# A change to a kernel

A Trainium2 kernel in raw Bass for eight cores. Each change is traced through the code before it is run; then its result is given, and at the end why.

## The inputs

From the reference program:

~~~python
D_MODEL = 1024
BATCH = 1
SEQ = 512
DEPTH = 1
MEM_LEN = 256
N_BRANCH = 3
CONV_WIDTH = D_MODEL // 2
CONV_TAPS = 3
SSM_WIDTH = D_MODEL // 2
SSM_GROUP = 16
SSM_GROUPS = SSM_WIDTH // SSM_GROUP
SSM_STATE = 64
XATTN_HEADS = 4
XATTN_HEAD_DIM = 128
XATTN_WIDTH = XATTN_HEADS * XATTN_HEAD_DIM
D_FF = 4 * D_MODEL
GATE_COLS = N_BRANCH * D_MODEL
IN_COLS = GATE_COLS + 3 * CONV_WIDTH + SSM_WIDTH + XATTN_WIDTH
ALPHA = (2.0 * DEPTH) ** 0.25
BETA = (8.0 * DEPTH) ** -0.25
LN_EPS = 1e-5
DT_MIN = 1e-3
DT_MAX = 1e-1
kernel_name = "hybrid_gated_conv_s5_xattn_deepnorm"
~~~

The reference program's inputs, by name, type and shape, before any split over the cores:

~~~text
x: float32 [1, 512, 1024]
mem: float32 [1, 256, 1024]
w_in: float32 [1, 1024, 5632]
b_gate: float32 [1, 3072]
conv_w: float32 [1, 3, 512]
w_conv_out: float32 [1, 512, 1024]
ssm_lam_re: float32 [1, 32, 64]
ssm_lam_im: float32 [1, 32, 64]
ssm_log_dt: float32 [1, 32]
ssm_b_re: float32 [1, 32, 64, 16]
ssm_b_im: float32 [1, 32, 64, 16]
ssm_c_re: float32 [1, 32, 16, 64]
ssm_c_im: float32 [1, 32, 16, 64]
ssm_d: float32 [1, 512]
w_glu: float32 [1, 512, 2048]
w_kv: float32 [1, 1024, 1024]
w_xattn_out: float32 [1, 512, 1024]
w_out: float32 [1, 1024, 1024]
ln1_g: float32 [1, 1024]
ln1_b: float32 [1, 1024]
w_up: float32 [1, 1024, 4096]
b_up: float32 [1, 4096]
w_down: float32 [1, 4096, 1024]
b_down: float32 [1, 1024]
ln2_g: float32 [1, 1024]
ln2_b: float32 [1, 1024]
~~~

## The kernel

This version passes the check below. Parts that the changes do not touch are left out, as marked.

~~~python
import math
from collections import namedtuple
from contextlib import ExitStack
import numpy as np
import concourse.bass as bass
from concourse import mybir
F32 = mybir.dt.float32
F32R = mybir.dt.float32r
I32 = mybir.dt.int32
ALU = mybir.AluOpType
ACT = mybir.ActivationFunctionType
AX = mybir.AxisListType
CORES = 8
P = 128
S, D, M = 512, 1024, 256
OWN = S // CORES
PREFIX = S - OWN
HALF = D // 2
KD = D // P
CW = D // 2
CB = CW // P
HEADS = CB
MT = M // P
GCH, NST = 16, 64
PAIRS = CW // GCH // 2
BP = PAIRS // CB
CHUNK = P
CHUNKS = S // CHUNK
LAST0 = 3 * CHUNK
OWN0 = PREFIX
D_FF = 4 * D
FP = D_FF // D
ALPHA = 2.0 ** 0.25
EPS = 1e-5
SCALE = float(P) ** -0.5
GATE_COLS = 3 * D
CONV_COL, U_COL, Q_COL = GATE_COLS, GATE_COLS + 3 * CW, GATE_COLS + 4 * CW
UNIT = 2048
SLOTS = 10
PARTS = [("x0", 1), ("u0", 1), ("x1", 1), ("u1", 1), ("ch", 4), ("g0", 4), ("g1", 4), ("bq", 4), ("mem", 1), ("kv", 4),
         ("g2", 4), ("conv", 2), ("xo", 2), ("glub", 2), ("glua", 2), ("out", 4), ("up", 4 * FP), ("down", 4 * FP)]
FIRST = {}
N_UNITS = 0
# ... lines 44 to 46 left out
U_ROOM, MEM_ROOM, KV_ROOM = SLOTS, SLOTS + 1, SLOTS + 3
ROOMS = {FIRST["glub"]: U_ROOM, FIRST["glua"]: MEM_ROOM, FIRST["glua"] + 1: MEM_ROOM + 1, FIRST["up"] + 4: KV_ROOM}
N_PLACES = SLOTS + len(ROOMS)
PLACE = []
# ... lines 51 to 54 left out
HALF_UNIT = UNIT // 2
SPLIT_BUFS = 3
SPLIT_UNITS = [FIRST["u1"]] + [FIRST["ch"] + i for i in range(4)] + [FIRST["kv"] + i for i in range(4)]
N_DVE_HALVES = 2 * 5
BU_AT = 4
DIRECT = [n for n in range(N_UNITS) if n not in SPLIT_UNITS + [FIRST["x0"], FIRST["x1"], FIRST["mem"]]]
def used(n):
    return DIRECT.index(n) + 1
def half_of(name, kt):
    if name == "u1":
        return kt // 2
    return 2 * SPLIT_UNITS.index(FIRST[name]) + kt
LAM_RE, LAM_IM, LOG_DT = 0, PAIRS, 2 * PAIRS
B_RE = 3 * PAIRS
B_IM = B_RE + PAIRS * GCH
D_SKIP = B_IM + PAIRS * GCH
TAPS = D_SKIP + CB
B_UP = TAPS + 3 * CB
IDENT = B_UP + D_FF // P
STEPS = IDENT + P
N_PARAMS = STEPS + CHUNK
B_DOWN, LN_ROWS = 6, 8
BIAS_ROWS = 16
UNREAD = {ACT.Exp: 41, ACT.Gelu_apprx_tanh: 42, ACT.Sigmoid: 43, ACT.Sqrt: 44}
MAGIC = 1.5 * 2.0 ** 23
LOG2E = 1.0 / math.log(2.0)
LN2_HI, LN2_LO = 0.693359375, math.log(2.0) - 0.693359375
TWO_PI_1 = 6.28125
TWO_PI_2 = round((2 * math.pi - TWO_PI_1) * 2 ** 19) / 2.0 ** 19
TWO_PI_3 = 2 * math.pi - TWO_PI_1 - TWO_PI_2
ANGLE_MAX = 1.0e5
TURN = 2 * 3.1415925
DT, MAG, ANG, TURNS, T1, T2, T3, T4, KR, KI, RDEN, A128R, A128I, A64R, A64I = range(15)
SIN, COS = range(2)
SEMAPHORES = """
    rates_in params_in c_in bias_in
    unit_used half_used hi_ready lo_ready kv_lo u0_hi u0_lo x_hi x_lo xo_ready mem_hi mem_lo
    u_out k_out k_T kT_out v_out bt_done bt_out uo_T uo_out e_done e_out m_done m_read acc_used
    c_out cz_ready cz_T conv_read z_ready bq_out bq_T bqT_out bu_done bu_read
    gates_out scores_done neg_max exps_done probs_ready probs_T pT_out o_done o_out
    states_ready y_done y_ready ys_ready gb_out merged m_T mT_out
    gain_done gain_out ln_stats ln_mixed var_ready sd_ready x1_ready x1_T x1T_out
    hpre_ready h_T relu_act h_ready result_ready
    angles sines bd_ready powers_ready mag_ready zeros_ready quarter_ready alpha_ready mixers_ready c_ready
    dve_chain pool_chain
""".split()
def build(nc, xu_in, xT_in, mem_in, units_in, params_in, c_in, bias_in, out):
    with ExitStack() as stack:
        def sbuf(name, *dims, dt=F32):
            return stack.enter_context(nc.sbuf_tensor(name, [P, *dims], dt))
        def two_turns(first, then, n):
            with nc.sbuf_tensor(first, [P, n], F32R) as parts:
                pass
            return parts, sbuf(then, n)
        def part(region, at, *dims):
            n = int(np.prod(dims))
            flat = region[:, at:at + n]
            if len(dims) == 1:
                return flat
            names = "abcd"[:len(dims)]
            return flat.rearrange(f"p ({' '.join(names)}) -> p {' '.join(names)}", **dict(zip(names[1:], dims[1:])))
        KS = KD // 2
        W1 = PAIRS * (OWN + 1)
        N_DECAYS = 4 * W1
# ... lines 119 to 126 left out
        params = sbuf("params", N_PARAMS)
        biases = sbuf("biases", HALF)
        xo = sbuf("xo", KD, OWN)
        bd_room = sbuf("bd_room", 2 * PAIRS * 2 * GCH)
# ... lines 131 to 138 left out
        small = sbuf("small", 64)
        alpha_I = sbuf("alpha_I", P)
        ps = stack.enter_context(nc.psum_tensor("ps", [P, 8, 512], F32))
        xh, xl = (part(x_parts, i * KS * S, KS, S) for i in range(2))
        x3h, x3l = (part(x_parts, 2 * KS * S + i * KS * P, KS, P) for i in range(2))
        E = [part(x_room, c * PAIRS * CHUNK, PAIRS, CHUNK) for c in range(2)]
# ... lines 145 to 152 left out
        u0_parts = w_hi[SPLIT_BUFS - 1], w_lo[SPLIT_BUFS - 1]
        late = iter(np.cumsum([0, 4 * HALF, 2 * M, 2 * MT * P, HEADS * OWN, CB * OWN, 2 * CW // 2, 2 * CW, 2 * HALF]))
        gains = part(split_room, next(late), 4, HALF)
        probs = part(split_room, next(late), 2, M)
        pT = part(split_room, next(late), 2 * MT, P)
# ... lines 158 to 160 left out
        C = part(split_room, next(late), 2, PAIRS, 2 * GCH)
        sg23 = part(split_room, next(late), 2, HALF)
        sg = [sg01[:, 0, :], sg01[:, 1, :], sg23[:, 0, :], sg23[:, 1, :]]
        u = part(u_room, 0, CHUNKS, CW)
# ... lines 165 to 169 left out
        turn_r, turn_i, run_r = (part(powers, i * W1, PAIRS, OWN + 1) for i in range(3))
        mm = part(powers, 0, 3, HALF)
        mT, x1, res = (part(powers, (3 + i) * HALF, HALF) for i in range(3))
        tmp64, kT = part(bu_room, 0, PAIRS, OWN), part(bu_room, PAIRS * OWN, HEADS, M)
        angle = [part(x_room, 2 * KS * (S + P), PAIRS, CHUNK), pw[1]]
        late_phases = [part(kv_room, c * PAIRS * (CHUNK - OWN - 1), PAIRS, CHUNK - OWN - 1) for c in range(2)]
        phase_r, phase_i = (phases[:, c, :, 1:] for c in (COS, SIN))
        Bd = part(bd_room, 0, 2, PAIRS, 2 * GCH).rearrange("p c q (g e) -> p c q g e", g=2)
        bq_rows, bqT = (part(bd_room, i * CW, CW) for i in range(2))
        BT = part(bu_room, 0, 2, CB, P)
        b_tmp = part(bu_room, 0, 4, PAIRS, GCH)
        uOwn = part(uo_room, 0, CW)
        cy = part(uo_room, 0, 2, CB, OWN)
        c_rows, cz_rows = (part(bu_room, 2 * CB * P + i * CW, CW) for i in range(2))
        ident, steps = (params[:, c:c + P] for c in (IDENT, STEPS))
        avg, diff = mixers[:, 0, :], mixers[:, 1, :]
        nmax, rmax, rsum, rinv = (small[:, 2 * i:2 * i + 2] for i in range(4))
        bn6, mv, mix = small[:, 8:14], small[:, 14:16], small[:, 16:19]
        ve, sd, ry, rt = (small[:, 20 + i:21 + i] for i in range(4))
        eps = small[:, 24:26]
        quarter = small[:, 26:28]
        s = namedtuple("Semaphores", SEMAPHORES)(*[stack.enter_context(nc.semaphore(n)) for n in SEMAPHORES])
        def several(name, n):
            return [stack.enter_context(nc.semaphore(f"{name}{i}")) for i in range(n)]
        unit_in, first_in = several("unit_in", N_PLACES), several("first_in", 2)
        last_in, out_in = several("last_in", 5), several("out_in", 2)
        U_BANK, C_BANK, H_BANK, CZ_BANK, UO_BANK, BT_BANK = 0, 4, 5, 4, 0, (0, 1)
        E_BANK, M_BANK, BU_BANK, B_BANK, Q_BANK, BQT_BANK = (0, 1), (2, 4), 2, 6, 7, 0
        K_BANK, V_BANK, KT_BANK, S_BANK, PT_BANK, O_BANK = (1, 6), (7, 0), (1, 7), 0, 7, 0
        GATE_BANK, YA_BANK, Y_BANK, YC_BANK, GA_BANK, GB_BANK = (6, 5, 5), 2, 3, 4, 5, 1
        MT_BANK, OUT_BANK, GAIN_BANK, LN_BANK, X1T_BANK = 7, 6, (0, 3, 4, 0), (7, 1), 5
        UP_BANK, HT_BANK, DOWN_BANK = (0, 1, 3, 6), ((7, 5), (4, 0)), 2
        def bank(i):
            return ps[:, i, :]
        def states_of(first, n):
            return ps[:, first:first + 2, :].rearrange("p a n -> p (a n)").rearrange("p (q n) -> p q n", n=n)[:, 0:PAIRS, :]
        def bu_of(c):
            return ps[:, BU_BANK:BU_BANK + BP, c * CB * OWN:(c + 1) * CB * OWN].rearrange("p a (b t) -> p b a t", t=OWN)
        def by_pair(a):
            return a.rearrange("p (b a) t -> p b a t", a=BP)
        def raw_half(n, i):
            return places[PLACE[n]][:, i * HALF_UNIT:(i + 1) * HALF_UNIT]
        def first_x(i):
            return places[i][:, 0:HALF_UNIT].rearrange("p (t n) -> p t n", n=S)
        def first_w(i):
            return places[i][:, HALF_UNIT:UNIT]
        def first_x_cols(cols):
            return ring[:, 0:2, 0:HALF_UNIT].rearrange("p a (t n) -> p a t n", n=S)[:, :, :, cols]
        def by_load(a):
            return a.rearrange("p (a t) n -> p a t n", a=2)
        def raw_kts(n, cols):
            return places[PLACE[n]].rearrange("p (t n) -> p t n", n=cols)
        def landed(engine, n):
            if n in (FIRST["x0"], FIRST["u0"]):
                engine.wait_ge(first_in[0], 16)
                engine.wait_ge(first_in[1], 16)
            else:
                engine.wait_ge(unit_in[PLACE[n]], 16 * PLACE[2:n + 1].count(PLACE[n]))
        block = stack.enter_context(nc.Block())
        @block.tensor
        def _(pe):
            def unit(n):
                landed(pe, n)
                return places[PLACE[n]]
            def transpose(dst, src):
                return pe.transpose(dst, src, ident)
            def own_x(kt):
                return xo[:, kt, :]
            def mm3(dst, lhs, rhs, start, stop):
                pe.matmul(dst, lhs[0], rhs[0], start=start, stop=False)
                pe.matmul(dst, lhs[0], rhs[1], start=False, stop=False)
                return pe.matmul(dst, lhs[1], rhs[0], start=False, stop=stop)
            def split_half(i):
                if i < N_DVE_HALVES:
                    pe.wait_ge(s.lo_ready, i + 1)
                else:
                    pe.wait_ge(s.kv_lo, i - N_DVE_HALVES + 1)
                return w_hi[i % SPLIT_BUFS], w_lo[i % SPLIT_BUFS]
            def cut(parts, at):
                return [a[:, at] for a in parts]
            def halves(b, rows, w, start, stop):
                for h in range(2):
                    last = pe.matmul(ps[h * OWN:(h + 1) * OWN, b, :], rows, w[:, h * HALF:(h + 1) * HALF], start=start, stop=stop)
                return last
            def add_rows(b, row, start, stop):
                for h in range(2):
                    last = pe.matmul(ps[h * OWN:(h + 1) * OWN, b, :], ident[:, row + h:row + h + 1].broadcast_to([P, OWN]), biases[:],
                                     start=start, stop=stop)
                return last
            def stream(name, b, rows, kts, first=0, bias=None, start=True, end=True):
                if bias is not None:
                    add_rows(b, bias, True, False)
                for kt in range(kts):
                    n = FIRST[name] + first + kt // 2
                    if n == N_UNITS - 1 and kt % 2:
                        for i in range(2):
                            pe.wait_ge(last_in[3 + i], 16)
                            cols = slice(i * HALF // 2, (i + 1) * HALF // 2)
                            w = raw_half(n, 1)[:, i * HALF:(i + 1) * HALF]
                            for h in range(2):
                                last = pe.matmul(ps[h * OWN:(h + 1) * OWN, b, cols], rows(kt), w[:, h * HALF // 2:(h + 1) * HALF // 2],
                                                 start=False, stop=i == 1)
                        last.then_inc(s.unit_used, 1)
                        return last
                    if n >= N_UNITS - 2:
                        pe.wait_ge(last_in[kt - kts + 4], 16)
                        w = raw_half(n, kt % 2)
                    else:
                        w = unit(n)[:, (kt % 2) * D:(kt % 2 + 1) * D]
                    last = halves(b, rows(kt), w, kt == 0 and start and bias is None, kt == kts - 1 and end)
                    if kt % 2:
                        last.then_inc(s.unit_used, 1)
                return last
            pe.wait_ge(first_in[0], 16)
            for kt in range(KS // 2):
                x_rows = first_x(0)[:, kt, :]
                w = first_w(0)[:, kt * CW:(kt + 1) * CW]
                for a in range(CHUNKS):
                    pe.matmul(bank(U_BANK + a), x_rows[:, a * P:(a + 1) * P], w, start=kt == 0, stop=False)
            pe.wait_ge(s.x_lo, 1)
            pe.wait_ge(s.u0_lo, 1)
            for kt in range(KS // 2):
                for a in range(CHUNKS):
                    last = mm3(bank(U_BANK + a), (x0h[:, kt, a * P:(a + 1) * P], x0l[:, kt, a * P:(a + 1) * P]),
                               cut(u0_parts, slice(kt * CW, (kt + 1) * CW)), False, False)
            last.then_inc(s.unit_used, 1)
            for kt in range(KS):
                if kt % 2 == 0:
                    pe.wait_ge(s.x_lo, kt // 2 + 2)
                    w = split_half(half_of("u1", kt))
                for a in range(CHUNKS):
                    last = mm3(bank(U_BANK + a), (xh[:, kt, a * P:(a + 1) * P], xl[:, kt, a * P:(a + 1) * P]),
                               cut(w, slice(kt % 2 * CW, (kt % 2 + 1) * CW)), False, kt == KS - 1)
                if kt % 2:
                    last.then_inc(s.half_used, 1)
# ... lines 305 to 348 left out
            for kt in range(KD):
# ... lines 350 to 355 left out
                if kt % 2:
                    last.then_inc(s.unit_used, 1)
            pe.wait_ge(s.bq_out, 2)
            pe.wait_ge(s.bt_out, 2)
# ... lines 360 to 407 left out
            def read_out(first, end):
                for q in range(first, end):
                    b, at = divmod(q, BP)
                    dst = ps[at * 2 * GCH:(at + 1) * 2 * GCH, Y_BANK, b * OWN:(b + 1) * OWN]
                    pe.matmul(dst, C[:, 0, q, :], state_r[:, q, :], start=True, stop=False)
                    last = pe.matmul(dst, C[:, 1, q, :], state_i[:, q, :], start=False, stop=True)
                return last
# ... lines 415 to 429 left out
            def gain_rows(i):
                add_rows(GAIN_BANK[i], LN_ROWS + 2 * i, True, True).then_inc(s.gain_done, 1)
            for i in range(2):
                gain_rows(i)
            pe.wait_ge(s.merged, 1)
            for i in range(4):
                last = transpose(ps[:, MT_BANK, i * P:(i + 1) * P], mm[:, 0, i * P:(i + 1) * P])
            last.then_inc(s.m_T, 1)
            gain_rows(2)
            pe.wait_ge(s.mT_out, 1)
            pe.wait_ge(s.alpha_ready, 1)
            def tile_of(rows, kt):
                h, nb = divmod(kt, 4)
                return rows[:, nb * P + h * OWN:nb * P + (h + 1) * OWN]
            stream("out", OUT_BANK, lambda kt: tile_of(mT, kt), 2, end=False)
            for kt in range(KD):
                h, j = divmod(kt, KD // 2)
                pe.matmul(ps[h * OWN:(h + 1) * OWN, OUT_BANK, j * P:(j + 1) * P], own_x(kt), alpha_I[:], start=False, stop=False)
            stream("out", OUT_BANK, lambda kt: tile_of(mT, kt + 2), KD - 2, first=1, start=False)
            add_rows(DOWN_BANK, B_DOWN, True, False)
            def mix_stats(n):
                pe.wait_ge(s.mixers_ready, 3)
                pe.matmul(ps[:, LN_BANK[n], 0:2], avg, eps, start=True, stop=False)
                pe.wait_ge(s.ln_stats, n + 1)
                pe.matmul(ps[:, LN_BANK[n], 0:2], avg, mv, start=False, stop=True)
                pe.matmul(ps[:, LN_BANK[n], 2:3], diff, mv[:, 0:1], start=True, stop=True).then_inc(s.ln_mixed, 1)
            mix_stats(0)
            pe.wait_ge(s.gain_out, 1)
            gain_rows(3)
            for i in range(4):
                pe.wait_ge(s.x1_ready, i // 2 + 1)
                last = transpose(ps[:, X1T_BANK, i * P:(i + 1) * P], x1[:, i * P:(i + 1) * P])
            last.then_inc(s.x1_T, 1)
            pe.matmul(bank(DOWN_BANK), alpha_I[:], x1, start=False, stop=False)
            pe.wait_ge(s.x1T_out, 1)
            pe.wait_ge(s.gain_out, 4)
            def turn_up(p):
                pe.wait_ge(s.hpre_ready, p + 1)
                if p >= 2:
                    pe.wait_ge(s.h_ready, p - 1)
                for i in range(4):
                    last = transpose(ps[:, HT_BANK[p % 2][i // 2], (i % 2) * P:(i % 2 + 1) * P], hpre[:, p % 2, i * P:(i + 1) * P])
                last.then_inc(s.h_T, 1)
            def up(p):
                stream("up", UP_BANK[p], lambda kt: tile_of(x1T, kt), KD, first=4 * p)
            def down(p):
                pe.wait_ge(s.h_ready, p + 1)
                return stream("down", DOWN_BANK, lambda kt: tile_of(hT[:, p], kt), KD, first=4 * p, start=False, end=p == FP - 1)
            up(0)
            for p in range(1, FP):
# ... lines 480 to 487 left out
        def _(sp):
            def freed(n):
                if n in DIRECT:
                    sp.wait_ge(s.unit_used, used(n))
                if n in SPLIT_UNITS:
                    i = 2 * (SPLIT_UNITS.index(n) + 1)
                    sp.wait_ge(s.lo_ready if i <= N_DVE_HALVES else s.kv_lo, i if i <= N_DVE_HALVES else i - N_DVE_HALVES)
                if n in (FIRST["x0"], FIRST["u0"]):
                    sp.wait_ge(s.unit_used, used(FIRST["u0"]))
                if n in (FIRST["x0"], FIRST["u0"], FIRST["x1"]):
                    sp.wait_ge(s.xo_ready, 2)
                    sp.wait_ge(s.x_lo, 4)
# ... lines 500 to 505 left out
            for n in range(2, N_UNITS):
# ... lines 507 to 522 left out
                if n >= N_UNITS - 2:
                    cuts = (0, D, 2 * D) if n == N_UNITS - 2 else (0, D, D + HALF, 2 * D)
                    for i in range(len(cuts) - 1):
                        at = slice(cuts[i], cuts[i + 1])
                        sp.dma_start(places[PLACE[n]][:, at], src[:, at]).then_inc(last_in[i + 2 * (n - N_UNITS + 2)], 16)
                else:
                    sp.dma_start(places[PLACE[n]], src).then_inc(unit_in[PLACE[n]], 16)
                if n == FIRST["u1"]:
                    sp.dma_start(params[:, B_RE:], params_in[:, B_RE:]).then_inc(s.params_in, 16)
            for i in range(2):
                sp.wait_ge(s.result_ready, i + 1)
                half = slice(i * HALF // 2, (i + 1) * HALF // 2)
                sp.dma_start(out[:, half], res[:, half]).then_inc(out_in[i], 16)
            for i in range(2):
                sp.wait_ge(out_in[i], 16)
        @block.gpsimd
        def _(pool):
            links = [0]
            def link(ins):
                ins.then_inc(s.pool_chain, 1)
                links[0] += 1
                pool.wait_ge(s.pool_chain, links[0])
            pool.memset(quarter[:, SIN:SIN + 1], 0.0).then_inc(s.quarter_ready, 1)
            pool.memset(quarter[:, COS:COS + 1], TURN / 4).then_inc(s.quarter_ready, 1)
            pool.memset(biases[:], 0.0).then_inc(s.zeros_ready, 1)
            pool.memset(bd_room[:], 0.0).then_inc(s.bd_ready, 1)
            pool.wait_ge(s.bd_ready, 1)
            pool.memset(u[OWN:P, CHUNKS - 1, :], 0.0).then_inc(s.bd_ready, 1)
            pool.wait_ge(s.bd_ready, 2)
            pool.wait_ge(s.u0_hi, 1)
            pool.tensor_tensor(u0_parts[1], first_w(1), u0_parts[0].bitcast(F32), ALU.subtract).then_inc(s.u0_lo, 1)
            landed(pool, FIRST["x0"])
            pool.tensor_copy(by_load(xo[:, 0:KS, :]), first_x_cols(slice(OWN0, S))).then_inc(s.xo_ready, 1)
            landed(pool, FIRST["x1"])
            pool.tensor_copy(xo[:, KS:KD, :], raw_kts(FIRST["x1"], S)[:, :, OWN0:]).then_inc(s.xo_ready, 1)
            pool.wait_ge(s.params_in, 16)
            pool.tensor_scalar(alpha_I[:], ident, ALPHA, None, ALU.mult).then_inc(s.alpha_ready, 1)
            pool.wait_ge(s.m_done, 1)
            link(pool.tensor_copy(mags, sm[:, MAG, :].unsqueeze(2).broadcast_to([P, PAIRS, OWN + 1])))
# ... lines 562 to 572 left out
            link(pool.tensor_scalar(avg, avg, 0.5, None, ALU.mult))
            pool.tensor_tensor(diff, ident, avg, ALU.subtract).then_inc(s.mixers_ready, 1)
            pool.memset(eps[:, 0:1], 0.0).then_inc(s.mixers_ready, 1)
            pool.memset(eps[:, 1:2], EPS).then_inc(s.mixers_ready, 1)
        @block.scalar
        def _(act):
            act.wait_ge(s.zeros_ready, 1)
            act.dma_start(biases[0:BIAS_ROWS], bias_in).then_inc(s.bias_in, 16)
            def copy(dst, src, done):
                act.activation(dst, src, ACT.Copy).then_inc(done, 1)
            def load_table(func):
                unread = UNREAD[func]
                act.activation(small[:, unread:unread + 1], ident[:, 0:1], func)
            def split_hi(first, end):
                for i in range(first, end):
                    n = SPLIT_UNITS[i // 2]
                    if i % 2 == 0:
                        landed(act, n)
                    if i >= SPLIT_BUFS:
                        act.wait_ge(s.half_used, i - SPLIT_BUFS + 1)
                    copy(w_hi[i % SPLIT_BUFS], raw_half(n, i % 2), s.hi_ready)
# ... lines 594 to 602 left out
            copy(by_load(x3h), first_x_cols(slice(LAST0, S)), s.x_hi)
            act.wait_ge(s.unit_used, used(FIRST["u0"]))
            split_hi(2, N_DVE_HALVES)
            act.wait_ge(s.half_used, half_of("u1", KS - 1) + 1)
# ... lines 607 to 614 left out
            for i, (c, turns) in enumerate(((SIN, TURN), (COS, -TURN))):
                act.wait_ge(s.angles, i + 1)
                act.activation(phases[:, c], angle[c][:, :, 0:OWN + 1], ACT.Sin, bias=quarter[:, c:c + 1], scale=turns).then_inc(s.sines, 1)
                act.activation(late_phases[c], angle[c][:, :, OWN + 1:], ACT.Sin, bias=quarter[:, c:c + 1], scale=turns).then_inc(s.sines, 1)
            def gate(g):
                act.wait_ge(s.unit_used, used(FIRST[f"g{g}"] + 3))
                act.activation(sg[g], bank(GATE_BANK[g]), ACT.Sigmoid).then_inc(s.gates_out, 1)
            gate(0)
            gate(1)
# ... lines 624 to 627 left out
            for c in range(2):
                act.wait_ge(s.bt_done, c + 1)
                copy(BT[:, c].rearrange("p b n -> p (b n)"), bank(BT_BANK[c]), s.bt_out)
            act.wait_ge(s.unit_used, used(FIRST["bq"] + 3))
            copy(bq_rows[:, 0:CW // 2], ps[:, B_BANK, 0:CW // 2], s.bq_out)
            copy(bq_rows[:, CW // 2:CW], ps[:, Q_BANK, 0:CW // 2], s.bq_out)
            split_hi(N_DVE_HALVES, N_DVE_HALVES + 1)
            act.wait_ge(s.bq_T, 1)
            copy(bqT, bank(BQT_BANK), s.bqT_out)
            split_hi(N_DVE_HALVES + 1, N_DVE_HALVES + SPLIT_BUFS)
            split_hi(N_DVE_HALVES + SPLIT_BUFS, 2 * len(SPLIT_UNITS))
            act.wait_ge(s.half_used, 2 * len(SPLIT_UNITS))
            act.dma_start(c_in_rows, c_in).then_inc(s.c_in, 16)
            for mt in range(MT):
                copy(k_rows[:, mt, :], bank(K_BANK[mt]), s.k_out)
            for mt in range(MT):
                copy(v[:, mt, :], bank(V_BANK[mt]), s.v_out)
            act.wait_ge(s.k_T, 1)
            for i in range(2):
                copy(kT[:, 2 * i:2 * i + 2, :].rearrange("p h m -> p (h m)"), bank(KT_BANK[i]), s.kT_out)
            act.wait_ge(s.params_in, 16)
            load_table(ACT.Exp)
            act.wait_ge(s.neg_max, 1)
            for nb in range(2):
                act.activation(probs[:, nb, :], ps[:, S_BANK, nb * M:(nb + 1) * M], ACT.Exp, bias=nmax[:, nb:nb + 1], scale=SCALE,
                               accum_out=rsum[:, nb:nb + 1]).then_inc(s.exps_done, 1)
            gate(2)
            act.wait_ge(s.probs_T, 1)
            copy(pT.rearrange("p a n -> p (a n)"), bank(PT_BANK), s.pT_out)
            act.wait_ge(s.o_done, 1)
            copy(oT.rearrange("p h t -> p (h t)"), ps[:, O_BANK, 0:HEADS * OWN], s.o_out)
            load_table(ACT.Gelu_apprx_tanh)
            act.wait_ge(s.y_ready, CB)
            act.activation(ysT, cy[:, 0], ACT.Gelu_apprx_tanh).then_inc(s.ys_ready, 1)
            load_table(ACT.Sigmoid)
            act.wait_ge(s.unit_used, used(FIRST["glub"] + 1))
            act.activation(sg[3], bank(GB_BANK), ACT.Sigmoid).then_inc(s.gb_out, 1)
            def gain_copy(i):
                act.wait_ge(s.gain_done, i + 1)
                copy(gains[:, i, :], bank(GAIN_BANK[i]), s.gain_out)
            gain_copy(0)
            gain_copy(1)
            act.wait_ge(s.m_T, 1)
            copy(mT, bank(MT_BANK), s.mT_out)
            load_table(ACT.Sqrt)
            gain_copy(2)
            def sqrt_var(n):
                act.wait_ge(s.var_ready, n + 1)
                act.activation(sd, ve, ACT.Sqrt).then_inc(s.sd_ready, 1)
            sqrt_var(0)
            gain_copy(3)
            act.wait_ge(s.x1_T, 1)
            copy(x1T, bank(X1T_BANK), s.x1T_out)
            def copy_up(p):
                act.wait_ge(s.unit_used, used(FIRST["up"] + 4 * p + 3))
                if p >= 2:
                    act.wait_ge(s.h_T, p - 1)
                copy(hpre[:, p % 2, :], bank(UP_BANK[p]), s.hpre_ready)
            def relu_up(p):
                act.wait_ge(s.h_T, p + 1)
                if p:
                    act.wait_ge(s.h_ready, p)
                for nb in range(2):
                    for h in range(2):
                        at = nb * P + h * OWN
                        c = B_UP + p * KD + 4 * h + nb
                        act.activation(relu[:, at:at + OWN], ps[:, HT_BANK[p % 2][0], at:at + OWN], ACT.Relu,
                                       bias=params[:, c:c + 1]).then_inc(s.relu_act, 1)
            copy_up(0)
# ... lines 697 to 702 left out
        def _(dve):
            links = [0]
            def link(ins):
                ins.then_inc(s.dve_chain, 1)
                links[0] += 1
                dve.wait_ge(s.dve_chain, links[0])
            def tt(dst, a, b, op):
                link(dve.tensor_tensor(dst, a, b, op))
            def sv(i):
                return sm[:, i, :]
            def vexp(dst, src):
                c, n, r, bits = sv(T1), sv(T2), sv(T3), smi[:]
                link(dve.tensor_scalar(c, src, -104.0, 89.0, ALU.max, ALU.min))
# ... lines 716 to 727 left out
            dve.wait_ge(s.x_hi, 1)
            dve.tensor_tensor(x0l, first_x(1), x0h.bitcast(F32), ALU.subtract).then_inc(s.x_lo, 1)
            dve.wait_ge(s.rates_in, 16)
            vexp(sv(DT), ld)
# ... lines 732 to 737 left out
            link(dve.tensor_scalar(sv(TURNS), sv(ANG), 1.0 / (2 * math.pi), None, ALU.mult))
            def split_lo(first, end, done=s.lo_ready):
                for i in range(first, end):
                    dve.wait_ge(s.hi_ready, i + 1)
                    dve.tensor_tensor(w_lo[i % SPLIT_BUFS], raw_half(SPLIT_UNITS[i // 2], i % 2), w_hi[i % SPLIT_BUFS].bitcast(F32),
                                      ALU.subtract).then_inc(done, 1)
            def split_kv(first, end):
                split_lo(N_DVE_HALVES + first, N_DVE_HALVES + end, s.kv_lo)
            for i in range(2):
                dve.wait_ge(s.x_hi, i + 2)
                dve.tensor_tensor(xl[:, 2 * i:2 * i + 2, :], raw_kts(FIRST["x1"], S)[:, 2 * i:2 * i + 2, :],
                                  xh[:, 2 * i:2 * i + 2, :].bitcast(F32), ALU.subtract).then_inc(s.x_lo, 1)
                split_lo(i, i + 1)
            dve.wait_ge(s.x_hi, 4)
            dve.tensor_tensor(by_load(x3l), first_x_cols(slice(LAST0, S)), by_load(x3h.bitcast(F32)), ALU.subtract).then_inc(s.x_lo, 1)
            dve.wait_ge(s.params_in, 16)
            table = [P, PAIRS, CHUNK]
# ... lines 755 to 757 left out
            split_lo(2, 3)
            dve.tensor_tensor(angle[SIN], angle[SIN], angle[COS], ALU.subtract).then_inc(s.angles, 1)
            dve.wait_ge(s.angles, 1)
            dve.scalar_tensor_tensor(angle[COS], angle[SIN], -1.0, angle[SIN], ALU.mult, ALU.max).then_inc(s.angles, 1)
            split_lo(3, N_DVE_HALVES)
            dve.wait_ge(s.c_out, 1)
            dve.tensor_tensor(cz_rows, c_rows, bank(H_BANK), ALU.mult).then_inc(s.cz_ready, 1)
            tt(sv(T4), lr, sv(DT), ALU.mult)
            vexp(sv(MAG), sv(T4))
# ... lines 767 to 774 left out
            for c, out_c in ((SIN, 1), (COS, 0)):
                link(dve.tensor_tensor(pw[out_c][:, :, 0:OWN + 1], pw[0][:, :, 0:OWN + 1], phases[:, c], ALU.mult))
                link(dve.tensor_tensor(pw[out_c][:, :, OWN + 1:], pw[0][:, :, OWN + 1:], late_phases[c], ALU.mult))
            dve.memset(small[:, 40:41], 0.0).then_inc(s.powers_ready, 1)
            dve.wait_ge(s.cz_T, 1)
            czT = bank(CZ_BANK).rearrange("p (b t) -> p b t", t=P)
# ... lines 781 to 827 left out
            def split_mem():
                landed(dve, FIRST["mem"])
                dve.wait_ge(s.half_used, half_of("ch", KD - 1) + 1)
                for i in range(2):
                    at = slice(i * KS, (i + 1) * KS)
                    dve.tensor_copy(mem_h[:, at, :], raw_kts(FIRST["mem"], M)[:, at, :]).then_inc(s.mem_hi, 1)
                for i in range(2):
                    dve.wait_ge(s.mem_hi, i + 1)
                    at = slice(i * KS, (i + 1) * KS)
                    dve.tensor_tensor(mem_l[:, at, :], raw_kts(FIRST["mem"], M)[:, at, :], mem_h[:, at, :].bitcast(F32),
                                      ALU.subtract).then_inc(s.mem_lo, 1)
            dve.wait_ge(s.m_done, 1)
            mr, mi = (states_of(M_BANK[c], CHUNKS * GCH).rearrange("p q (a c) -> p q a c", c=GCH) for c in range(2))
# ... lines 841 to 882 left out
            def flat(a):
                return a.rearrange("p q t -> p (q t)")
# ... lines 885 to 891 left out
            tt(tr, ri, phase_r, ALU.mult)
            dve.tensor_tensor(state_r, state_r, tmp64, ALU.subtract)
            dve.scalar_tensor_tensor(state_i, ti, -1.0, tr, ALU.mult, ALU.subtract).then_inc(s.states_ready, 1)
            dve.wait_ge(s.scores_done, 1)
            link(dve.tensor_reduce(rmax, bank(S_BANK).rearrange("p (a m) -> p a m", m=M), axis=AX.X, op=ALU.max))
            dve.tensor_scalar(nmax, rmax, -SCALE, None, ALU.mult).then_inc(s.neg_max, 1)
            dve.wait_ge(s.exps_done, 2)
# ... lines 899 to 903 left out
                dve.scalar_tensor_tensor(cy[:, 0, b, :], uT[:, b, :], params[:, D_SKIP + b:D_SKIP + b + 1],
                                         ps[:, Y_BANK, b * OWN:(b + 1) * OWN], ALU.mult, ALU.add).then_inc(s.y_ready, 1)
            m0, m1, m2 = (mm[:, i, :] for i in range(3))
            dve.wait_ge(s.unit_used, used(FIRST["conv"] + 1))
            dve.wait_ge(s.gates_out, 3)
            dve.wait_ge(s.y_done, 1)
            tt(m0, bank(YA_BANK), sg[0], ALU.mult)
            dve.wait_ge(s.unit_used, used(FIRST["xo"] + 1))
            tt(m1, bank(YC_BANK), sg[2], ALU.mult)
            tt(m0, m0, m1, ALU.add)
            dve.wait_ge(s.gb_out, 1)
            tt(m1, sg[1], sg[3], ALU.mult)
            dve.wait_ge(s.unit_used, used(FIRST["glua"] + 1))
            tt(m2, bank(GA_BANK), m1, ALU.mult)
            dve.tensor_tensor(m0, m0, m2, ALU.add).then_inc(s.merged, 1)
            def norm(n, row, gain, dst, done, pieces):
                link(dve.bn_stats(bn6, row))
                dve.bn_aggr(mv, bn6).then_inc(s.ln_stats, 1)
                dve.wait_ge(s.ln_mixed, n + 1)
                link(dve.tensor_copy(mix, ps[:, LN_BANK[n], 0:3]))
                dve.scalar_tensor_tensor(ve, mix[:, 2:3], mix[:, 2:3], mix[:, 1:2], ALU.mult, ALU.add).then_inc(s.var_ready, 1)
                link(dve.scalar_tensor_tensor(dst, row, mix[:, 0:1], gains[:, gain, :], ALU.subtract, ALU.mult))
                dve.wait_ge(s.var_ready, n + 1)
                dve.wait_ge(s.sd_ready, n + 1)
                link(dve.reciprocal(ry, sd))
                link(dve.scalar_tensor_tensor(rt, ry, ry, ve, ALU.mult, ALU.mult))
                link(dve.tensor_scalar(rt, rt, -0.5, 1.5, ALU.mult, ALU.add))
                tt(ry, ry, rt, ALU.mult)
                for i in range(pieces):
                    at = slice(i * HALF // pieces, (i + 1) * HALF // pieces)
                    dve.scalar_tensor_tensor(dst[:, at], dst[:, at], ry, gains[:, gain + 1, at], ALU.mult, ALU.add).then_inc(done, 1)
            dve.wait_ge(s.unit_used, used(FIRST["out"] + 3))
            dve.wait_ge(s.gain_out, 2)
            norm(0, bank(OUT_BANK), 0, x1, s.x1_ready, 2)
            for p in range(FP):
                dve.wait_ge(s.h_T, p + 1)
                if p:
                    dve.wait_ge(s.h_ready, p)
                for nb in range(2):
                    for h in range(2):
                        at = nb * P + h * OWN
                        c = B_UP + p * KD + 4 * h + 2 + nb
                        link(dve.tensor_scalar(relu[:, 2 * P + at:2 * P + at + OWN], ps[:, HT_BANK[p % 2][1], at:at + OWN],
                                               params[:, c:c + 1], 0.0, ALU.add, ALU.max))
                dve.wait_ge(s.relu_act, 4 * (p + 1))
                dve.tensor_tensor(hT[:, p, :], relu, relu, ALU.mult).then_inc(s.h_ready, 1)
            dve.wait_ge(s.unit_used, used(N_UNITS - 1))
            norm(1, bank(DOWN_BANK), 2, res, s.result_ready, 2)
def layout(x, mem, w_in, b_gate, conv_w, w_conv_out, ssm_lam_re, ssm_lam_im, ssm_log_dt, ssm_b_re, ssm_b_im, ssm_c_re,
           ssm_c_im, ssm_d, w_glu, w_kv, w_xattn_out, w_out, ln1_g, ln1_b, w_up, b_up, w_down, b_down, ln2_g, ln2_b):
    def k_units(w, per, cols):
        return w.reshape(-1, per, P, cols).transpose(0, 2, 1, 3).reshape(-1, P, UNIT)
    win = w_in[0]
    ch = win[:, CONV_COL + CW:CONV_COL + 3 * CW]
    bq = np.concatenate([win[:, CONV_COL:CONV_COL + CW], win[:, Q_COL:Q_COL + CW]], axis=1)
    gates = [win[:, g * D:(g + 1) * D] for g in range(3)]
    wide = [ch, gates[0], gates[1], bq, w_kv[0], gates[2], w_conv_out[0], w_xattn_out[0], w_glu[0][:, D:2 * D], w_glu[0][:, 0:D],
            w_out[0]] + [w_up[0][:, p * D:(p + 1) * D] for p in range(FP)] + [w_down[0]]
    units = np.concatenate([k_units(win[:, U_COL:U_COL + CW], UNIT // CW, CW)] + [k_units(w, UNIT // D, D) for w in wide])
    last = units[-1, :, D:].reshape(P, 2, 2, HALF // 2).transpose(0, 2, 1, 3).reshape(P, D)
    units = np.concatenate([units[:-1], np.concatenate([units[-1:, :, :D], last[None]], axis=2)])
    def states(a):
        return a.reshape(PAIRS, 2, NST, -1).transpose(1, 2, 0, 3).reshape(P, -1)
    log_dt = np.broadcast_to(ssm_log_dt[0].reshape(2 * PAIRS, 1), (2 * PAIRS, NST))
    ssm = np.concatenate([states(a) for a in (ssm_lam_re[0], ssm_lam_im[0], log_dt, ssm_b_re[0], ssm_b_im[0])], axis=1)
    c_rows = np.stack([w[0].reshape(PAIRS, 2, GCH, NST).transpose(1, 3, 0, 2) for w in (ssm_c_re, ssm_c_im)], axis=2)
    vec = np.concatenate([ssm_d[0].reshape(CB, P).T, conv_w[0].reshape(3 * CB, P).T, b_up[0].reshape(D_FF // P, P).T], axis=1)
    params = np.concatenate([ssm, vec, np.eye(P), np.tile(np.arange(CHUNK), (P, 1))], axis=1).astype(np.float32)
    bias = np.concatenate([a[0].reshape(-1, HALF) for a in (b_gate, b_down, ln1_g, ln1_b, ln2_g, ln2_b)])
    shared = dict(mem=mem[0].T.reshape(KD, P, M).transpose(1, 0, 2).reshape(P, UNIT), units=units[1:], params=params,
                  c=c_rows.reshape(P, 2, PAIRS, GCH), bias=bias)
    shared = {k: np.ascontiguousarray(a) for k, a in shared.items()}
    first = units[0]
    padded = np.concatenate([np.zeros((PREFIX, D), np.float32), x[0]])
    own = []
    for core in range(CORES):
        window = padded[core * OWN:core * OWN + S]
        window = np.concatenate([window[i:min(i + CHUNK, PREFIX)][::-1] for i in range(0, PREFIX, CHUNK)] + [window[PREFIX:S]])
        xT = window.T.reshape(2, KD // 2, P, S).transpose(0, 2, 1, 3).reshape(2, P, 2, HALF_UNIT)
        xu = np.concatenate([xT[0].transpose(1, 0, 2), first.reshape(P, 2, HALF_UNIT).transpose(1, 0, 2)], axis=2)
        own.append(dict(xu=np.ascontiguousarray(xu), xT=np.ascontiguousarray(xT[1].reshape(P, UNIT))))
    return shared, own
def program(nc, shapes):
    aps = {f"{name}_in": nc.dram_tensor(f"in_{name}", list(shape), F32, kind="ExternalInput").ap() for name, shape in shapes.items()}
    out = nc.dram_tensor("out", [P, HALF], F32, kind="ExternalOutput").ap()
    build(nc, **aps, out=out)
# ... lines 990 to 1001 left out
    rows = [result.results[core]["out"].reshape(2, OWN, HALF).transpose(1, 0, 2).reshape(OWN, D) for core in range(CORES)]
    return np.concatenate(rows)[None]
~~~

## The check

Each version is built for the chip and then run in the instruction-level simulator with its race detector on. The run must end, and the outputs must be finite and agree with the reference within bounds. A version can fail by a data race, a semaphore race, a deadlock, NaN or inf, wrong values, a read of memory that it has not written, or a refusal by the build. The simulator fills memory that was never written with NaN and refuses most reads of bytes that still belong to an earlier tile.

## Change 1, to the kernel above

~~~diff
--- before.py
+++ after.py
@@ -93,7 +93,7 @@
     c_out cz_ready cz_T conv_read z_ready bq_out bq_T bqT_out bu_done bu_read
     gates_out scores_done neg_max exps_done probs_ready probs_T pT_out o_done o_out
     states_ready y_done y_ready ys_ready gb_out merged m_T mT_out
-    gain_done gain_out ln_stats ln_mixed var_ready sd_ready x1_ready x1_T x1T_out
+    gain_done gain_out cols_done ln_stats ln_mixed var_ready sd_ready x1_ready x1_T x1T_out
     hpre_ready h_T relu_act h_ready result_ready
     angles sines bd_ready powers_ready mag_ready zeros_ready quarter_ready alpha_ready mixers_ready c_ready
     dve_chain pool_chain
@@ -184,7 +184,7 @@
         ident, steps = (params[:, c:c + P] for c in (IDENT, STEPS))
         avg, diff = mixers[:, 0, :], mixers[:, 1, :]
         nmax, rmax, rsum, rinv = (small[:, 2 * i:2 * i + 2] for i in range(4))
-        bn6, mv, mix = small[:, 8:14], small[:, 14:16], small[:, 16:19]
+        bn6, mv, mix = small[:, 44:56], small[:, 14:16], small[:, 16:19]
         ve, sd, ry, rt = (small[:, 20 + i:21 + i] for i in range(4))
         eps = small[:, 24:26]
         quarter = small[:, 26:28]
@@ -268,8 +268,8 @@
                             w = raw_half(n, 1)[:, i * HALF:(i + 1) * HALF]
                             for h in range(2):
                                 last = pe.matmul(ps[h * OWN:(h + 1) * OWN, b, cols], rows(kt), w[:, h * HALF // 2:(h + 1) * HALF // 2],
-                                                 start=False, stop=i == 1)
-                        last.then_inc(s.unit_used, 1)
+                                                 start=False, stop=True)
+                            last.then_inc(s.cols_done, 1)
                         return last
                     if n >= N_UNITS - 2:
                         pe.wait_ge(last_in[kt - kts + 4], 16)
@@ -664,7 +664,8 @@
             act.activation(sg[3], bank(GB_BANK), ACT.Sigmoid).then_inc(s.gb_out, 1)
             def gain_copy(i):
                 act.wait_ge(s.gain_done, i + 1)
-                copy(gains[:, i, :], bank(GAIN_BANK[i]), s.gain_out)
+                scale = 1.0 if i % 2 else -0.5
+                act.activation(gains[:, i, :], bank(GAIN_BANK[i]), ACT.Copy, scale=scale).then_inc(s.gain_out, 1)
             gain_copy(0)
             gain_copy(1)
             act.wait_ge(s.m_T, 1)
@@ -916,8 +917,10 @@
             dve.wait_ge(s.unit_used, used(FIRST["glua"] + 1))
             tt(m2, bank(GA_BANK), m1, ALU.mult)
             dve.tensor_tensor(m0, m0, m2, ALU.add).then_inc(s.merged, 1)
+            def stats(row, i):
+                cols = slice(i * HALF // 2, (i + 1) * HALF // 2)
+                link(dve.bn_stats(bn6[:, 6 * i:6 * i + 6], row[:, cols]))
             def norm(n, row, gain, dst, done, pieces):
-                link(dve.bn_stats(bn6, row))
                 dve.bn_aggr(mv, bn6).then_inc(s.ln_stats, 1)
                 dve.wait_ge(s.ln_mixed, n + 1)
                 link(dve.tensor_copy(mix, ps[:, LN_BANK[n], 0:3]))
@@ -927,13 +930,14 @@
                 dve.wait_ge(s.sd_ready, n + 1)
                 link(dve.reciprocal(ry, sd))
                 link(dve.scalar_tensor_tensor(rt, ry, ry, ve, ALU.mult, ALU.mult))
-                link(dve.tensor_scalar(rt, rt, -0.5, 1.5, ALU.mult, ALU.add))
-                tt(ry, ry, rt, ALU.mult)
+                link(dve.scalar_tensor_tensor(ry, rt, -3.0, ry, ALU.add, ALU.mult))
                 for i in range(pieces):
                     at = slice(i * HALF // pieces, (i + 1) * HALF // pieces)
                     dve.scalar_tensor_tensor(dst[:, at], dst[:, at], ry, gains[:, gain + 1, at], ALU.mult, ALU.add).then_inc(done, 1)
             dve.wait_ge(s.unit_used, used(FIRST["out"] + 3))
             dve.wait_ge(s.gain_out, 2)
+            for i in range(2):
+                stats(bank(OUT_BANK), i)
             norm(0, bank(OUT_BANK), 0, x1, s.x1_ready, 2)
             for p in range(FP):
                 dve.wait_ge(s.h_T, p + 1)
@@ -947,7 +951,9 @@
                                                params[:, c:c + 1], 0.0, ALU.add, ALU.max))
                 dve.wait_ge(s.relu_act, 4 * (p + 1))
                 dve.tensor_tensor(hT[:, p, :], relu, relu, ALU.mult).then_inc(s.h_ready, 1)
-            dve.wait_ge(s.unit_used, used(N_UNITS - 1))
+            for i in range(2):
+                dve.wait_ge(s.cols_done, i + 1)
+                stats(bank(DOWN_BANK), i)
             norm(1, bank(DOWN_BANK), 2, res, s.result_ready, 2)
 def layout(x, mem, w_in, b_gate, conv_w, w_conv_out, ssm_lam_re, ssm_lam_im, ssm_log_dt, ssm_b_re, ssm_b_im, ssm_c_re,
            ssm_c_im, ssm_d, w_glu, w_kv, w_xattn_out, w_out, ln1_g, ln1_b, w_up, b_up, w_down, b_down, ln2_g, ln2_b):
~~~

### Trace

1. The hunks in order.
   - Semaphore list: `cols_done` is added.
   - `bn6` moves from `small[:, 8:14]` (6 columns) to `small[:, 44:56]` (12 columns).
   - Last unit in `stream`: `stop=True` on both column halves. The single `unit_used` increment is replaced by one `cols_done` increment per half. Bank touched: `DOWN_BANK` = 2.
   - `gain_copy`: even `i` is scaled by -0.5, odd `i` by 1.0, into `gains`.
   - `stats(row, i)` is new: `bn_stats` over 256 columns into six columns of `bn6`. The `bn_stats` inside `norm` is removed.
   - Newton step: two instructions become one, `(rt - 3) * ry`.
   - First norm: two `stats` calls on `OUT_BANK` = 6 before it.
   - Second norm: the wait on `unit_used` becomes `cols_done` 1, stats 0, `cols_done` 2, stats 1, on bank 2.

2. Semaphore counts. The last unit enters the special branch once, at `n == N_UNITS - 1 and kt % 2`, which is the final kt of `down(3)`. With i = 0 `cols_done` becomes 1, with i = 1 it becomes 2. Could a removed `unit_used` increment starve a wait? The last unit's own count was `used(N_UNITS - 1)`, and the printed wait on it is the one removed. The `freed` waits concern units whose place is loaded again, and no unit follows the last. Unit N_UNITS-2 still increments at its odd kt through the ordinary tail. No printed wait is left short.

3. Arithmetic of the norm. Before: ry' = ry(1.5 - 0.5 rt). Now: ry' = (rt - 3) ry = -2 ry(1.5 - 0.5 rt). `dst` first gets (row - mean) times `gains[gain]`, with gain = 0 or 2, both even, so scaled by -0.5. The product -0.5 * -2 = 1. `gains[gain + 1]` is index 1 or 3, scale 1.0, so the additive rows are intact. In-place `ry` as output and second tensor is one element per partition, and the preceding `rt` write is linked. The values agree.

4. Statistics layout. `bn6[:, 0:6]` holds the columns 0:256 and `bn6[:, 6:12]` the columns 256:512. `bn_aggr(mv, bn6)` combines two groups of equal size. Each `stats` call links, so the aggregate reads finished records. Column 55 is inside `small`, which has 64 columns.

5. Who else writes columns 44 to 55 of `small`? `UNREAD = {ACT.Exp: 41, ACT.Gelu_apprx_tanh: 42, ACT.Sigmoid: 43, ACT.Sqrt: 44}`, and `load_table` runs `act.activation(small[:, unread:unread + 1], ident[:, 0:1], func)`. So `load_table(ACT.Sqrt)` writes column 44, now the first column of `bn6`. The former range 8:14 missed it. This write carries no increment.

6. Is that write ordered before the first `bn_stats`?
   - ScalarE order: `gain_copy(0)`, `gain_copy(1)` (`gain_out` = 2), `copy(mT, ...)` (`mT_out` = 1), `load_table(ACT.Sqrt)`, `gain_copy(2)` (`gain_out` = 3), `sqrt_var(0)`.
   - VectorE before `stats(bank(OUT_BANK), 0)`: `unit_used` at `used(FIRST["out"] + 3)`, and `gain_out` at 2.
   - The value `gain_out` = 2 is signalled by an instruction before the table load.
   - The `unit_used` value comes from TensorE, which waited on `mT_out` 1 and `alpha_ready`. `mT_out` is again signalled before the table load.
   - TensorE's wait `gain_out` 1 is no later either, and `gain_out` 3 is not waited on before the `out` stream ends.
   No increment at or after the Sqrt dummy is waited on before `bn_stats` writes `small[:, 44:50]`. The two writes to column 44 are unordered, and so is the dummy's write against the read by `bn_aggr`. ScalarE would normally get there first in time, but nothing forces it. The next `var_ready` wait on ScalarE comes after the dummy and orders nothing backwards. This is a write-write race on SBUF present in the dependence graph of every schedule.

7. What would the second norm add? The Sqrt dummy runs once, and `sqrt_var(0)`'s `sd_ready` was waited on by VectorE since, so column 44 is quiet by then.

8. Second norm, bank 2. TensorE for i = 0: `pe.wait_ge(last_in[3], 16)`, two matmuls to columns 0:256 on partitions 0:64 and 64:128, then `cols_done` = 1. For i = 1: `pe.wait_ge(last_in[4], 16)`, two matmuls to columns 256:512 of the same bank and the same partitions. VectorE meanwhile passes `dve.wait_ge(s.cols_done, 1)` and reads `bank(DOWN_BANK)[:, 0:256]`. Does anything hold the i = 1 matmuls until that read has ended? TensorE waits only for a load there, and VectorE signals nothing it waits on. The byte ranges are disjoint, but the Trainium skill's PSUM page says that a TensorE write and a VectorE read in one bank and quadrant at the same time raise `PSUM_COLLISION`, disjoint columns included. All four quadrants are shared. When `last_in[4]` has arrived early, the matmuls follow immediately and overlap the read. The former code waited for both halves, so the overlap is new.

9. Accumulation flags. Both halves keep `start=False` and the bank was opened by `add_rows(DOWN_BANK, B_DOWN, True, False)`, so `stop=True` on the first half clears no bits. The Trainium skill's PSUM page says the last-matmul flag has no observable effect. On hardware, then, the values stay right.

10. First norm, bank 6. Both `stats` calls come after the wait for all of `out`, so TensorE has no pending write to bank 6 there. The `gains` copies 0 and 1 are complete by `gain_out` 2. Gains 2 and 3 keep the same signals as before: TensorE waits `gain_out` 4 before `up(0)`, which precedes the `cols_done` increments that the second norm waits for. The scaled Copy reads PSUM and writes SBUF with an immediate scale, which is legal for ScalarE.

11. Weighing. No count starves and the algebra closes, so deadlock and wrong values are unlikely. Two unordered pairs remain. The first is ScalarE's Sqrt dummy and VectorE's `bn_stats` on `small[:, 44]`, unordered on every schedule and met first in the run. The second is the bank 2 conflict between the final matmuls and the early statistics. Both are data races. The forecast is that the race detector stops this version, most likely at column 44 of `small`, otherwise at bank 2.

Verdict before the run: it fails with a data race (chance of passing: 5 in 100).

### Result

The version failed with a data race.

~~~text
RaceCondition: Single-core race (core 0)
WRITE(small) without proper synchronization with prior op WRITE(small) which is Activation instruction #70, but this WRITE is only synchronized with Activation instructions through #69.
Prior Instruction I-1323 : ACT Activation out=[dt.float32@small_set+44:[[64, 128], [1, 1]]] in=[dt.float32@params_set+608:[[864, 128], [1, 1]], 0, 1, 0] func=ActivationFunctionType.Sqrt 
Current Instruction I-1722 : DVE BNStats wait:S[gain_out]>=2 out=[dt.float32@small_set+44:[[64, 128], [1, 6]]] in=[dt.float32@ps_set+3072:[[4096, 128], [1, 256]]]  update:S[dve_chain]++1
~~~

## Why change 1 failed

Another version passed the same check. Against the failing version (the hunks that bear on the fault; 5 others are left out):

~~~diff
--- before.py
+++ after.py
@@ -184,7 +184,7 @@
         ident, steps = (params[:, c:c + P] for c in (IDENT, STEPS))
         avg, diff = mixers[:, 0, :], mixers[:, 1, :]
         nmax, rmax, rsum, rinv = (small[:, 2 * i:2 * i + 2] for i in range(4))
-        bn6, mv, mix = small[:, 44:56], small[:, 14:16], small[:, 16:19]
+        bn6, mv, mix = small[:, 48:60], small[:, 14:16], small[:, 16:19]
         ve, sd, ry, rt = (small[:, 20 + i:21 + i] for i in range(4))
         eps = small[:, 24:26]
         quarter = small[:, 26:28]
@@ -198,7 +198,7 @@
         K_BANK, V_BANK, KT_BANK, S_BANK, PT_BANK, O_BANK = (1, 6), (7, 0), (1, 7), 0, 7, 0
         GATE_BANK, YA_BANK, Y_BANK, YC_BANK, GA_BANK, GB_BANK = (6, 5, 5), 2, 3, 4, 5, 1
         MT_BANK, OUT_BANK, GAIN_BANK, LN_BANK, X1T_BANK = 7, 6, (0, 3, 4, 0), (7, 1), 5
-        UP_BANK, HT_BANK, DOWN_BANK = (0, 1, 3, 6), ((7, 5), (4, 0)), 2
+        UP_BANK, HT_BANK, DOWN_BANK = (0, 1, 3, 1), ((7, 5), (4, 0)), (2, 6)
         def bank(i):
             return ps[:, i, :]
         def states_of(first, n):
@@ -264,10 +270,9 @@
                     if n == N_UNITS - 1 and kt % 2:
                         for i in range(2):
                             pe.wait_ge(last_in[3 + i], 16)
-                            cols = slice(i * HALF // 2, (i + 1) * HALF // 2)
                             w = raw_half(n, 1)[:, i * HALF:(i + 1) * HALF]
                             for h in range(2):
-                                last = pe.matmul(ps[h * OWN:(h + 1) * OWN, b, cols], rows(kt), w[:, h * HALF // 2:(h + 1) * HALF // 2],
+                                last = pe.matmul(ps[h * OWN:(h + 1) * OWN, b[i], 0:HALF // 2], rows(kt), w[:, h * HALF // 2:(h + 1) * HALF // 2],
                                                  start=False, stop=True)
                             last.then_inc(s.cols_done, 1)
                         return last
@@ -953,8 +963,8 @@
                 dve.tensor_tensor(hT[:, p, :], relu, relu, ALU.mult).then_inc(s.h_ready, 1)
             for i in range(2):
                 dve.wait_ge(s.cols_done, i + 1)
-                stats(bank(DOWN_BANK), i)
-            norm(1, bank(DOWN_BANK), 2, res, s.result_ready, 2)
+                stats(i, ps[:, DOWN_BANK[i], 0:HALF // 2])
+            norm(1, ps[:, DOWN_BANK[0]:DOWN_BANK[1] + 1:DOWN_BANK[1] - DOWN_BANK[0], 0:HALF // 2], 2, res, s.result_ready, 2)
 def layout(x, mem, w_in, b_gate, conv_w, w_conv_out, ssm_lam_re, ssm_lam_im, ssm_log_dt, ssm_b_re, ssm_b_im, ssm_c_re,
            ssm_c_im, ssm_d, w_glu, w_kv, w_xattn_out, w_out, ln1_g, ln1_b, w_up, b_up, w_down, b_down, ln2_g, ln2_b):
     def k_units(w, per, cols):
~~~

The message names two writes to column 44 of `small`. The change moved `bn6` from `small[:, 8:14]` to `small[:, 44:56]`, but `UNREAD` has `ACT.Sqrt: 44`, so `load_table(ACT.Sqrt)` stores its dummy result there. ScalarE runs `gain_copy(1)` (`gain_out` = 2), `copy(mT, ...)`, the dummy (I-1323, Activation #70), then `gain_copy(2)`. VectorE's first `bn_stats` (I-1722, reading `ps_set+3072`, bank 6) waits for `gain_out>=2` and for the `out` units. Both trace back only to ScalarE work before the dummy, which matches "only synchronized with Activation instructions through #69". The dummy has no increment of its own, and no later ScalarE signal is awaited before this write. In the starting kernel columns 8 to 13 kept the statistics away from every `UNREAD` column.

The repair line `bn6 = small[:, 48:60]` cures this: columns 48 to 59 miss 41 to 44, so no dummy result falls on the statistics.

The deciding rule is in the message: two writes of the same bytes need an ordering. On a chip, a dummy landing between `bn_stats` and `bn_aggr` would spoil the first field of the first record. The missing order is real, but the dummy is issued right after `copy(mT, ...)`, whose signal also lets the `out` stream begin, so it likely lands before that long stream ends; no run shows how often it would lose (not run).

The trace in hindsight. Steps 5 and 6 decided it: column 44 is shared and every awaited signal precedes the Sqrt dummy. The message confirms both, down to `gain_out` 2. Step 6's remark that ScalarE "would normally get there first in time" is a guess about timing.

Step 8's second fault, the bank 2 overlap of the last two matmuls with the first statistics, was not reached by this result (not run). By the PSUM page it can raise `PSUM_COLLISION` on a chip. The passing version lacks it: `DOWN_BANK` is `(2, 6)`, the late matmuls write `b[i]`, and statistics 0 read bank 2 while the second half goes to bank 6.

To carry over. When a scratch range in a shared small tensor is moved or widened, list every other writer and reader of its new columns, including dummy outputs whose values nobody reads, and for each earlier compute access by another engine check that an awaited increment sits on it or on a later compute instruction of that engine.
